# A change to a kernel

A Trainium2 kernel in Tile for eight cores. Each change is traced through the code before it is run; then its result is given, and at the end why.

## The inputs

From the reference program:

~~~python
D_MODEL = 1024
BATCH = 1
SEQ = 512
DEPTH = 1
GRID_W = 64
CTX_LEN = 256
HEAD_DIM = 64
NA_WIDTH = D_MODEL // 2
NA_HEADS = NA_WIDTH // HEAD_DIM
NA_ROWS = 8
NA_COLS = 16
CONV_CH = D_MODEL // 4
CONV_K = 3
FOURIER_WIDTH = D_MODEL - NA_WIDTH - CONV_CH
FOURIER_GROUPS = 4
FOURIER_GROUP_DIM = FOURIER_WIDTH // FOURIER_GROUPS
IN_WIDTH = 3 * NA_WIDTH + 3 * CONV_CH + FOURIER_WIDTH
N_EXPERTS = 16
CAPACITY_FACTOR = 2
EXPERT_HIDDEN = 256 * (-(-8 * D_MODEL // (3 * 256)))
N_MOD = 6
RMS_EPS = 1e-6
NEG_INF = -1e30
kernel_name = 'hybrid_na_conv_fourier_ec_block'
_drawn_inputs = setup_float32
def setup_float32(seed: int = 0) -> dict:
    key = jax.random.key(0)
    ks = jax.random.split(key, 20)
    d = D_MODEL
    nrm = lambda k, shape, s: jax.random.normal(k, shape, jnp.float32) * s
    return {
        'x': nrm(ks[0], (BATCH, SEQ, d), 1.0),
        'c': nrm(ks[1], (BATCH, d), 1.0),
        'ctx': nrm(ks[2], (BATCH, CTX_LEN, d), 1.0),
        'c_ctx': nrm(ks[3], (d,), 1.0),
        'w_mod': nrm(ks[4], (DEPTH, d, N_MOD * d), 0.5 * d ** -0.5),
        'b_mod': nrm(ks[5], (DEPTH, N_MOD * d), 0.02),
        'g_pre_mix': 1.0 + nrm(ks[6], (DEPTH, d), 0.05),
        'g_post_mix': 1.0 + nrm(ks[7], (DEPTH, d), 0.05),
        'g_pre_ffn': 1.0 + nrm(ks[8], (DEPTH, d), 0.05),
        'g_post_ffn': 1.0 + nrm(ks[9], (DEPTH, d), 0.05),
        'w_in': nrm(ks[10], (DEPTH, d, IN_WIDTH), d ** -0.5),
        'rpb': nrm(ks[11], (DEPTH, NA_HEADS, 2 * NA_ROWS - 1, 2 * NA_COLS - 1), 0.1),
        'conv_w': nrm(ks[12], (DEPTH, CONV_K, CONV_CH), CONV_K ** -0.5),
        'g_mix_out': 1.0 + nrm(ks[13], (DEPTH, d), 0.05),
        'w_out': nrm(ks[14], (DEPTH, d, d), d ** -0.5),
        'w_router': nrm(ks[15], (DEPTH, d, N_EXPERTS), d ** -0.5),
        'w_gate': nrm(ks[16], (DEPTH, N_EXPERTS, d, EXPERT_HIDDEN), d ** -0.5),
        'w_up': nrm(ks[17], (DEPTH, N_EXPERTS, d, EXPERT_HIDDEN), d ** -0.5),
        'w_down': nrm(ks[18], (DEPTH, N_EXPERTS, EXPERT_HIDDEN, d), EXPERT_HIDDEN ** -0.5),
    }
def setup_float32(seed=0):
    import zlib
    import numpy as np
    out = dict(_drawn_inputs(seed))
    spreads = {}
    factors = {'g_post_ffn': 3.803, 'rpb': 2.994}
    for name, (base, spread) in spreads.items():
        noise = np.random.default_rng([zlib.crc32(name.encode()), seed]).standard_normal(out[name].shape)
        drawn = base * np.exp(spread * noise) if base else spread * noise
        out[name] = jnp.asarray(drawn.astype(out[name].dtype))
    for name, factor in factors.items():
        out[name] = (out[name] * factor).astype(out[name].dtype)
    return out
def setup_inputs():
    return {k: jnp.asarray(v).astype(jnp.bfloat16) for k, v in setup_float32(0).items()}
~~~

## The kernel

This version passes the check below. Parts that the changes do not touch are left out, as marked.

~~~python
import numpy as np
import concourse.bass as bass
from concourse import mybir
BF = mybir.dt.bfloat16
F32 = mybir.dt.float32
ALU = mybir.AluOpType
ACTF = mybir.ActivationFunctionType
AX = mybir.AxisListType
EPS = 1e-6
TINY = 1e-37
def input_shard_spec():
    a = ("core_a", "core_b", "hbm")
# ... lines 13 to 20 left out
def _constants():
    p = np.arange(128)
    t2, ul, ur = np.meshgrid(np.arange(4), np.arange(16), np.arange(8), indexing="ij")
# ... lines 24 to 32 left out
    cl = p // 8
# ... lines 34 to 47 left out
def kernel(tc, ins, outs):
    import ml_dtypes
    nc = tc.nc
    V, A, T, G, SP = nc.vector, nc.scalar, nc.tensor, nc.gpsimd, nc.sync
# ... lines 52 to 58 left out
    def bc(ap, shape):
        return ap.to_broadcast(shape)
    from contextlib import ExitStack
    es = ExitStack()
    with es:
        ARENA = 54 * 1024
        NS = 37
        RING = es.enter_context(tc.sbuf_pool(name="ring", bufs=1))
        AR = es.enter_context(tc.sbuf_pool(name="arena", bufs=1))
        PS = es.enter_context(tc.psum_pool(name="ps", bufs=1))
        placed = {False: [], True: []}
        def al(name, shape, dt, a, b, top=False):
            size = int(np.prod(shape[1:])) * (4 if dt == F32 else 2)
            size = -(-size // 32) * 32
            off = 0
            for o, s in sorted((o, s) for o, s, pa, pb in placed[top] if not (pb < a or b < pa)):
                if o - off >= size:
                    break
                off = max(off, o + s)
            assert off + size <= (NS * 4096 if top else ARENA), (name, off + size)
            placed[top].append((off, size, a, b))
            if top:
                return RING.tile(list(shape), dt, name=name, tag=name, offset=NS * 4096 - off - size)
            return AR.tile(list(shape), dt, name=name, tag=name, offset=off)
# ... lines 83 to 88 stand in the diff
        gmat = al("gmat", [128, 128], F32, 0, 6)
        epsc = al("epsc", [128, 1], F32, 0, END)
        dmy = al("dmy", [128, 1], F32, 0, END)
        io64 = al("io64", [64, 64], F32, 0, END)
# ... lines 93 to 104 stand in the diff
        vstB = al("vstB", [35, 128], BF, 0, 3)
# ... lines 106 to 110 left out
        xr = al("xr", [128, 6, 1024], BF, 0, 2, top=True)
        w = al("w", [128, 8, 352], BF, 0, 2, top=True)
        cfs = al("cfs", [128, 1024], F32, 0, 4)
        dfts = al("dfts", [64, 64], F32, 0, 4)
        wrb = al("wrb", [128, 8, 16], BF, 0, 4)
# ... lines 116 to 128 stand in the diff
        for g in range(3):
            SP.dma_start(out=w[:, :, 64 * g:64 * g + 64], in_=win[:, :, bass.ds(pid * 64 + 512 * g, 64)])
# ... lines 131 to 136 stand in the diff
        G.dma_start(out=vstB[24:32, 0:64], in_=gm[0:512].rearrange("(r p) -> r p", p=64))
        G.dma_start(out=vstB[24:32, 64:96], in_=gm[512:768].rearrange("(r p) -> r p", p=32))
        G.dma_start(out=vstB[24:32, 96:128], in_=gm[768:1024].rearrange("(r p) -> r p", p=32))
        G.dma_start(out=vstB[32:35, 0:32], in_=ins["conv_w"][0])
        SP.dma_start(out=msk[:], in_=mask_d[:, :].rearrange("p (v f) -> p v f", v=3))
        SP.dma_start(out=dfts[:], in_=dft_d[bass.ds(pid % 2, 1), :, :].rearrange("a p f -> (a p) f"))
        SP.dma_start(out=wrb[:], in_=ins["w_router"][0].rearrange("(t p) e -> p t e", p=128))
        cfd = SP.dma_start(out=cfs[:], in_=cf_d[:, :])
        stream = [cfd]
        def wdma(out, in_):
            d = SP.dma_start(out=out, in_=in_)
            if len(stream) >= 3:
                tc.add_manual_dep(
                    d.ins, stream[-3].ins.name,
# ... lines 151 to 153 left out
            stream.append(d)
        nslot = [0]
        def slot(shape, n=1):
            i = nslot[0]
            nslot[0] += n
            return RING.tile(shape, BF, name=f"wt{i}", tag=f"wt{i}", offset=(i % NS) * 4096)
        wov = ins["w_out"][0]
        wo = slot([128, 8, 1024], 4)
        SP.dma_start(out=wo[0:64], in_=wov[0:512].rearrange("(r p) d -> p r d", p=64))
# ... lines 163 to 167 left out
        def load(store, key, shape, part, view):
# ... lines 169 to 172 left out
            jobs.append(job)
        def pump(upto):
            while jobs and nslot[0] < upto:
                jobs.pop(0)()
        def stream_expert(e):
            gv = ins["w_gate"][0, e].rearrange("(t p) f -> p t f", p=128)
            uv = ins["w_up"][0, e].rearrange("(t p) f -> p t f", p=128)
            dv = ins["w_down"][0, e].rearrange("(t p) d -> p t d", p=128)
# ... lines 181 to 190 left out
                        load(db, (cb, f0 // 8), [128, 8, 256], f1 - f0, dv[:, f0:f1, cb * 256:cb * 256 + 256])
# ... lines 192 to 202 stand in the diff
        V.memset(gmat[96:128, 96:128], 1.0 / 256)
        G.memset(onh[:], 1.0)
# ... lines 205 to 210 stand in the diff
        ex = al("ex", [128, 16], F32, 0, 0)
        A.activation(ex[:], vecc[:], ACTF.Exp, scale=-1.0)
        V.tensor_scalar(ex[:], ex[:], 1.0, None, ALU.add)
        V.reciprocal(ex[:], ex[:])
        sil = al("sil", [128, 16], F32, 0, 0)
        V.tensor_tensor(sil[:], vecc[:], ex[:], ALU.mult)
        s4 = al("s4", [128, 8, 4], BF, 0, 0)
# ... lines 218 to 237 stand in the diff
                T.matmul(pm[:, b, :], wmod[:, k, b * 128:(b + 1) * 128], s4[:, k, :], start=(k == 0), stop=(k == 7))
        pms = al("pms", [128, 6, 4], F32, 0, 0)
# ... lines 240 to 267 stand in the diff
                bc(bmod.unsqueeze(2), [128, 48, 2]), ALU.add)
# ... lines 269 to 274 stand in the diff
            wcl = al("wcl", [128, 8, 128], BF, 1, 3.1, top=True)
# ... lines 276 to 282 stand in the diff
                for kk in range(2):
# ... lines 284 to 304 stand in the diff
            cols = ((0, 128, 0), (128, 256, 0), (256, 352, 0), (64, 192, 1))
            pg = {}
            def project(gi):
                c0, c1, which = cols[gi]
                n = c1 - c0
                pp = ps((128, 256 if which else 512))
                hi, lo, src = (wch, wcl, cT) if which else (wh, wl, xT)
                o0 = 0 if which else c0
                for k in range(8):
# ... lines 314 to 319 stand in the diff
            tC = al("tC", [96, 512], F32, 3.4, 4, top=True)
            qT = al("qT", [64, 512], F32, 3, 4, top=True)
            kT = al("kT", [64, 640], F32, 3, 4, top=True)
            kcT = al("kcT", [64, 256], F32, 3, 4)
            vT = al("vT", [64, 640], F32, 3, 4, top=True)
# ... lines 325 to 330 stand in the diff
            pb = ps((128, 4, 2))
            bias = al("bias", [128, 4], F32, 2, 4)
            for gi, (c0, c1, which) in enumerate(cols):
                for k in range(8):
                    T.matmul(pb[0:c1 - c0, gi, :], w[:, k, c0:c1], shl[:, k, which, :], start=(k == 0), stop=(k == 7))
# ... lines 336 to 341 stand in the diff
            A.copy(R[:, 0:512].rearrange("p (c r) -> p r c", r=8), pr[:].rearrange("p (r c) -> p r c", r=8))
            pr2 = ps((128, 256))
# ... lines 344 to 370 stand in the diff
                T.matmul(p_[:, 0:256], qT[:, b * 128:(b + 1) * 128], kT[:, b * 128:b * 128 + 256], start=True, stop=False)
# ... lines 372 to 429 stand in the diff
            gh = al("gh", [128, 2, 64], F32, 4, 4, top=True)
            V.tensor_tensor(ef[:], ds_[:, 0:2, :], ds_[:, 2:4, :], ALU.add)
            V.tensor_tensor(gh[:], ds_[:, 0:2, :], ds_[:, 2:4, :], ALU.subtract)
            ab = al("ab", [128, 4, 64], F32, 4, 4, top=True)
            V.tensor_tensor(ab[:, 0, :], ef[:, 0, :], ef[:, 1, :], ALU.add)
            V.tensor_tensor(ab[:, 2, :], ef[:, 0, :], ef[:, 1, :], ALU.subtract)
            V.tensor_tensor(ab[:, 1, 0:32], gh[:, 0, 0:32], gh[:, 1, 32:64], ALU.subtract)
# ... lines 437 to 442 stand in the diff
            V.scalar_tensor_tensor(zc[:], zp[:, 2:514], cw[:, 2:3], zc[:], ALU.mult, ALU.add)
# ... lines 444 to 554 stand in the diff
            pa = ps()
            for r in range(8):
                for e in range(2):
# ... lines 558 to 585 stand in the diff
        slr = [al(f"sl{i}", [128, 2, 64], F32, 7, END) for i in range(2)]
        hidr = [al(f"hq{i}", [128, 2, 64], BF, 7, END) for i in range(2)]
        oT = al("oT", [128, 8, 64], BF, 7, END)
        oS = al("oS", [128, 1024], BF, 7, END)
        sgT = al("sgT", [128, 512], BF, 7, END)
        x1t = al("x1t", [64, 1024], F32, 7, END)
        g2t = al("g2t", [64, 1024], F32, 7, END)
        def gate_up(e, ci):
            pgu = ps((128, 2, 2, 64))
            for wi, store in enumerate((gt, ut)):
# ... lines 596 to 616 stand in the diff
# ... lines 617 to 621 left out
            for ci in range(NC):
# ... lines 623 to 625 left out
                if ci == 2:
                    pst = ps((128, 8, 64), BF)
                    for r in range(8):
                        T.transpose(pst[:, r, :], Sg[:, r, :, :].rearrange("p e s -> p (e s)"), idb[0:64, 0:64])
                    V.tensor_copy(sgT[:], pst[:].rearrange("p r t -> p (r t)"))
                    inc = cc.remote_dma_broadcast_einops(SGm[:], sgT[:], remote_sem=cc.sems[0], rearrange="R p (S t) -> S p R t")
# ... lines 632 to 634 left out
            pot = ps((64, 1024), BF)
            for d in range(8):
                T.transpose(pot[:, d * 128:(d + 1) * 128], oT[:, d, :], idb[:])
            V.tensor_copy(oS[0:64, :], pot[:])
            for cb in range(4):
                inc = cc.remote_dma_broadcast_einops(
                    OG[cb][0:64], oS[0:64, cb * 256:cb * 256 + 256], remote_sem=cc.sems[1 + cb], repeat="R p f -> S p R f")
# ... lines 642 to 649 left out
            for cb in range(4):
# ... lines 651 to 655 left out
                inc = cc.remote_dma_broadcast_einops(
                    OG[cb][64:128], oS[64:128, cb * 256:cb * 256 + 256], remote_sem=cc.sems[5 + cb], repeat="R p f -> S p R f")
                cc.wait_inc(cc.sems[5 + cb], inc, acquire=[OG[cb][64:128]])
            fr = al("fr", [64, 1], F32, 7, END)
            ob = al("ob", [64, 1024], BF, 7, END)
            for cb in range(4):
                pF = ps((64, 256))
                for r in range(8):
                    T.matmul(pF[:], SGm[:, r, :], OG[cb][:, r, :], start=(r == 0), stop=(r == 7))
                A.activation(jf[:], pF[:], ACTF.Square, accum_out=fs[:, cb:cb + 1])
                V.tensor_tensor(g2t[:, cb * 256:cb * 256 + 256], pF[:], g2t[:, cb * 256:cb * 256 + 256], ALU.mult)
        O = slot([64, 8, 1024], 4)
        with tc.collective(replica_groups=groups, shared_outs=[O[:]], sems=2) as cc:
            V.tensor_reduce(fr[:], fs[:], AX.X, ALU.add)
            A.activation(fr[:], fr[:], ACTF.Sqrt, bias=epsc[0:64], scale=1.0 / 1024)
            V.reciprocal(fr[:], fr[:])
            for q in range(2):
                sl_ = slice(q * 512, q * 512 + 512)
# ... lines 674 to 682 stand in the diff
            for l in range(8):
                (SP, A)[l % 2].dma_start(out=ov[l][:, :, sl_], in_=O[l * 8:(l + 1) * 8, :, sl_])
~~~

## The check

Each version is built for the chip and then run in the instruction-level simulator with its race detector on. The run must end, and the outputs must be finite and agree with the reference within bounds. A version can fail by a data race, a semaphore race, a deadlock, NaN or inf, wrong values, a read of memory that it has not written, or a refusal by the build. The simulator fills memory that was never written with NaN and refuses most reads of bytes that still belong to an earlier tile. Tile gives a tile its slot at its first write; tiles of one tag take their slots in the order in which the code first writes them, while other ready work may be reordered; a deadlock over slots is found when the kernel is built.

## Change 1, to the kernel above

~~~diff
--- before.py
+++ after.py
@@ -83,6 +83,12 @@
         def ps(shape=(128, 512), dt=F32, acc=False):
             return PS.tile(list(shape), dt, name="ps", tag="acc" if acc else "ps", bufs=1 if acc else 7)
         END = 99
+        bar = tc.no_sync_barrier
+        def warm(n, src):
+            p_ = ps()
+            for _ in range(n):
+                T.matmul(p_[:], idb[:], src, start=True, stop=True)
+            bar()
         idf = al("idf", [128, 128], F32, 0, END)
         idb = al("idb", [128, 128], BF, 0, END)
         ones = al("ones", [128, 128], F32, 0, END)
@@ -93,12 +99,14 @@
         vec = al("vec", [128, 104], F32, 0, 6)
         vecc = al("vecc", [128, 16], F32, 0, 6)
         modall = al("modall", [128, 8, 12], F32, 0, 6)
-        YR = al("YR", [128, 8, 64], F32, 0, 6)
+        YR = al("YR", [128, 8, 64], F32, 0, 5.2)
         G1 = al("G1", [128, 8], F32, 0, END)
         A2 = al("A2", [128, 8], F32, 0, END)
         SH2 = al("SH2", [128, 8], F32, 0, END)
         G2 = al("G2", [128, 8], F32, 0, END)
         x1 = al("x1", [128, 8, 64], F32, 0, END)
+        GA = al("GA", [128, 8], F32, 0, 6)
+        two = al("two", [128, 1], F32, 0, 6)
         wrf = al("wrf", [128, 8, 16], F32, 0, 6)
         vst0 = al("vst0", [16, 128], BF, 0, 0, top=True)
         vstA = al("vstA", [56, 128], BF, 0, 0, top=True)
@@ -116,13 +124,15 @@
         V.memset(vstB[:], 0.0)
         rows = lambda src: src.rearrange("(t p) -> t p", p=128)
         wmv = ins["w_mod"][0].rearrange("(t p) f -> p t f", p=128)
+        G.memset(idf[:], 0.0)
+        G.affine_select(out=idf[:], in_=idf[:], compare_op=ALU.not_equal, fill=1.0, base=0, pattern=[[-1, 128]], channel_multiplier=1)
+        bar()
+        SP.dma_start(out=vst0[0:8, :], in_=rows(ins["c"][0]))
+        A.dma_start(out=vst0[8:16, :], in_=rows(ins["c_ctx"]))
         A.dma_start(out=wmod[:], in_=wmv)
-        SP.dma_start(out=vst0[0:8, :], in_=rows(ins["c"][0]))
-        SP.dma_start(out=vst0[8:16, :], in_=rows(ins["c_ctx"]))
         SP.dma_start(out=rpbs[:], in_=ins["rpb"][0, 0])
         SP.dma_start(out=ohrs[:], in_=ohr_d[:, :].rearrange("d (k p) -> d k p", k=8))
-        A.dma_start(out=xr[:, 0:4, :], in_=ins["x"][0].rearrange("(i p) d -> p i d", p=128))
-        A.dma_start(out=xr[:, 4:6, :], in_=ins["ctx"][0].rearrange("(i p) d -> p i d", p=128))
+        SP.dma_start(out=xr[:, 0:4, :], in_=ins["x"][0].rearrange("(i p) d -> p i d", p=128))
         SP.dma_start(out=vstA[0:48, :], in_=rows(ins["b_mod"][0]))
         SP.dma_start(out=vstA[48:56, :], in_=rows(ins["g_pre_mix"][0]))
         win = ins["w_in"][0].rearrange("(t p) f -> p t f", p=128)
@@ -131,6 +141,7 @@
         SP.dma_start(out=w[:, :, 192:256], in_=win[:, :, bass.ds((pid // 2) * 64 + 2304, 64)])
         for g in range(3):
             SP.dma_start(out=w[:, :, 256 + 32 * g:288 + 32 * g], in_=win[:, :, bass.ds(pid * 32 + 1536 + 256 * g, 32)])
+        SP.dma_start(out=xr[:, 4:6, :], in_=ins["ctx"][0].rearrange("(i p) d -> p i d", p=128))
         for i, nm in enumerate(("g_post_mix", "g_pre_ffn", "g_post_ffn")):
             G.dma_start(out=vstB[8 * i:8 * i + 8, :], in_=rows(ins[nm][0]))
         gm = ins["g_mix_out"][0]
@@ -192,11 +203,11 @@
         stream_expert(0)
         stream_expert(1)
         pump(NS - 15)
-        G.memset(idf[:], 0.0)
-        G.affine_select(out=idf[:], in_=idf[:], compare_op=ALU.not_equal, fill=1.0, base=0, pattern=[[-1, 128]], channel_multiplier=1)
+        V.memset(epsc[:], EPS)
+        A.activation(dmy[:], epsc[:], ACTF.Exp)
         V.tensor_copy(idb[:], idf[:])
-        V.memset(epsc[:], EPS)
         V.memset(ones[:], 1.0 / 1024)
+        V.memset(two[:], 2.0 / 1024)
         V.memset(gmat[:], 0.0)
         V.memset(gmat[0:64, 0:64], 1.0 / 512)
         V.memset(gmat[64:96, 64:96], 1.0 / 256)
@@ -205,6 +216,13 @@
         G.affine_select(out=onh[:], in_=onh[:], compare_op=ALU.is_ge, fill=0.0, base=0, pattern=[[-8, 16]], channel_multiplier=1)
         G.affine_select(out=onh[:], in_=onh[:], compare_op=ALU.is_ge, fill=0.0, base=7, pattern=[[8, 16]], channel_multiplier=-1)
         G.iota(io64[:], pattern=[[1, 64]], base=0, channel_multiplier=0, allow_small_or_imprecise_dtypes=True)
+        natrow = al("natrow", [128, 512], F32, 0, 5.3)
+        natc = al("natc", [128, 8], F32, 0, 5.3)
+        G.iota(natrow[:].rearrange("p (c r) -> p c r", r=8), pattern=[[1, 64], [64, 8]], base=0, channel_multiplier=0, allow_small_or_imprecise_dtypes=True)
+        G.iota(natc[:], pattern=[[8, 8]], base=0, channel_multiplier=0, allow_small_or_imprecise_dtypes=True)
+        eT = al("eT", [128, 8, 48], BF, 0, 0, top=True)
+        V.memset(eT[:], 0.0)
+        bar()
         pvt = ps((128, 16), BF)
         T.transpose(pvt[:], vst0[:], idb[0:16, 0:16])
         V.tensor_copy(vecc[:], pvt[:])
@@ -218,20 +236,22 @@
         sv = sil[:].rearrange("p (c t) -> p t c", c=2)
         V.tensor_copy(s4[:, :, 0:2], sv)
         V.tensor_tensor(s4[:, :, 2:4], sv, s4[:, :, 0:2], ALU.subtract)
+        bar()
         pe_ = ps((128, 8, 31))
         for rk in range(8):
             T.matmul(pe_[:, rk, :], ohrs[:, rk, :], rpbs[:], start=True, stop=True)
-        eT = al("eT", [128, 8, 48], F32, 0, 0, top=True)
-        V.memset(eT[:], 0.0)
         V.tensor_copy(eT[:, :, 8:39], pe_[:])
-        bacc_ = al("bacc", [128, 32, 8], F32, 0, 2, top=True)
-        for cl in range(16):
+        bacc_ = al("bacc", [128, 32, 8], BF, 0, 2, top=True)
+        def shift(cl):
             s = 15 - cl
             src = eT[:, :, s:s + 32].rearrange("p r j -> p j r")
             if cl == 0:
                 V.tensor_scalar(bacc_[:], src, onh[:, 0:1], None, ALU.mult)
             else:
                 V.scalar_tensor_tensor(bacc_[:], src, onh[:, cl:cl + 1], bacc_[:], ALU.mult, ALU.add)
+        for cl in range(8):
+            shift(cl)
+        bar()
         pm = ps((128, 6, 4))
         for b in range(6):
             for k in range(8):
@@ -240,28 +260,28 @@
         V.tensor_copy(pms[:], pm[:])
         modl = al("modl", [128, 6, 2], F32, 0, 1)
         V.tensor_tensor(modl[:], pms[:, :, 0:2], pms[:, :, 2:4], ALU.add)
+        bar()
         Y = al("Y", [128, 512], F32, 3, 5)
         with tc.collective(replica_groups=groups, shared_outs=[modall[:], YR[:]], sems=2) as cc:
             inc = cc.remote_dma_broadcast_einops(
                 modall[:], modl[:].rearrange("p b c -> p (b c)"), remote_sem=cc.sems[0], repeat="R p f -> S p R f")
             cc.wait_inc(cc.sems[0], inc, acquire=[modall[:]])
-            natrow = al("natrow", [128, 512], F32, 0, 5)
-            natc = al("natc", [128, 8], F32, 0, 5)
-            G.iota(natrow[:].rearrange("p (c r) -> p c r", r=8), pattern=[[1, 64], [64, 8]], base=0, channel_multiplier=0, allow_small_or_imprecise_dtypes=True)
-            G.iota(natc[:], pattern=[[8, 8]], base=0, channel_multiplier=0, allow_small_or_imprecise_dtypes=True)
+            for cl in range(8, 16):
+                shift(cl)
             pvt = ps((128, 56), BF)
             T.transpose(pvt[:], vstA[:], idb[0:56, 0:56])
             V.tensor_copy(vec[:, 0:56], pvt[:])
             bmod, gpre = vec[:, 0:48], vec[:, 48:56]
+            bar()
             xT = al("xT", [128, 8, 512], BF, 1, 3.4, top=True)
             cT = al("cT", [128, 8, 256], BF, 1, 3.1, top=True)
             junk = al("junk", [128, 1024], BF, 1, 2, top=True)
-            junk2 = al("junk2", [128, 1024], BF, 1, 2, top=True)
             for k in range(8):
                 pt = ps((128, 512), BF)
                 for i in range(4):
                     T.transpose(pt[:, i * 128:(i + 1) * 128], xr[:, i, k * 128:(k + 1) * 128], idb[:])
                 (A.copy if k % 2 else V.tensor_copy)(xT[:, k, :].rearrange("p (c r) -> p r c", r=8), pt[:].rearrange("p (r c) -> p r c", r=8))
+            bar()
             mod = al("mod", [128, 48, 2], F32, 1, 4)
             V.tensor_tensor(
                 mod[:], modall[:].rearrange("p r (b c) -> p (r b) c", c=2),
@@ -269,6 +289,7 @@
             a1 = al("a1", [128, 2, 8], F32, 1, 2, top=True)
             for c in range(2):
                 V.scalar_tensor_tensor(a1[:, c, :], mod[:, 8:16, c], 1.0, gpre, ALU.add, ALU.mult)
+            bar()
             wh = al("wh", [128, 8, 352], BF, 1, 3.4, top=True)
             wl = al("wl", [128, 8, 352], BF, 1, 3.4, top=True)
             wch = al("wch", [128, 8, 128], BF, 1, 3.1, top=True)
@@ -276,7 +297,6 @@
             for k in range(8):
                 A.activation(wh[:, k, :], w[:, k, :], ACTF.Copy, scale=a1[:, 0, k:k + 1])
                 V.scalar_tensor_tensor(wl[:, k, :], w[:, k, :], a1[:, 0, k:k + 1], wh[:, k, :], ALU.mult, ALU.subtract)
-            for k in range(8):
                 G.tensor_scalar(wch[:, k, :], w[:, k, 64:192], a1[:, 1, k:k + 1], None, ALU.mult)
             for k in range(0, 8, 2):
                 pt = ps((128, 2, 256), BF)
@@ -284,21 +304,20 @@
                     for i in range(2):
                         T.transpose(pt[:, kk, i * 128:(i + 1) * 128], xr[:, 4 + i, (k + kk) * 128:(k + kk + 1) * 128], idb[:])
                 V.tensor_copy(cT[:, k:k + 2, :], pt[:])
+            bar()
             ss = al("ss", [128, 6], F32, 1, 2, top=True)
             rs = al("rs", [128, 6], F32, 1, 2, top=True)
             R = al("R", [128, 768], F32, 1, 3.4, top=True)
-            for i in range(4):
+            for i in range(6):
                 A.activation(junk[:], xr[:, i, :], ACTF.Square, accum_out=ss[:, i:i + 1])
             for k in range(8):
                 V.scalar_tensor_tensor(wcl[:, k, :], w[:, k, 64:192], a1[:, 1, k:k + 1], wch[:, k, :], ALU.mult, ALU.subtract)
-            for i in range(4, 6):
-                V.scalar_tensor_tensor(junk2[:], xr[:, i, :], 1.0, xr[:, i, :], ALU.mult, ALU.mult, accum_out=ss[:, i:i + 1])
-            A.activation(rs[:], ss[:], ACTF.Sqrt, bias=epsc[:], scale=1.0 / 1024)
-            A.activation(dmy[:], rs[:, 0:1], ACTF.Exp, scale=0.0)
-            V.reciprocal(rs[:], rs[:])
             shl = al("shl", [128, 8, 2, 2], BF, 1, 2, top=True)
             V.tensor_copy(shl[:, :, :, 0], mod[:, 0:8, :])
             V.tensor_tensor(shl[:, :, :, 1], mod[:, 0:8, :], shl[:, :, :, 0], ALU.subtract)
+            A.activation(rs[:], ss[:], ACTF.Sqrt, bias=epsc[:], scale=1.0 / 1024)
+            A.activation(dmy[:], rs[:, 0:1], ACTF.Exp, scale=0.0)
+            bar()
             BB = al("BB", [128, 3, 256], BF, 2, 4)
             V.tensor_tensor(
                 BB[:], bc(bacc_[:].rearrange("p j r -> p (j r)").unsqueeze(1), [128, 3, 256]), msk[:], ALU.add)
@@ -314,6 +333,7 @@
                     T.matmul(pp[0:n, :], hi[:, k, o0:o0 + n], src[:, k, :], start=(k == 0), stop=False)
                     T.matmul(pp[0:n, :], lo[:, k, o0:o0 + n], src[:, k, :], start=False, stop=(k == 7))
                 pg[gi] = pp
+                bar()
             tA = al("tA", [128, 512], F32, 3, 3.1, top=True)
             tD = al("tD", [128, 256], F32, 3.1, 3.2, top=True)
             tB = al("tB", [128, 512], F32, 3.2, 3.3, top=True)
@@ -325,6 +345,7 @@
             vcT = al("vcT", [64, 256], F32, 3, 4)
             fT = al("fT", [64, 512], F32, 3, 4, top=True)
             project(0)
+            project(3)
             for t in (kT, vT):
                 G.memset(t[:, 0:64], 0.0)
                 G.memset(t[:, 576:640], 0.0)
@@ -336,6 +357,9 @@
             for gi, (c0, c1, which) in enumerate(cols):
                 n = c1 - c0
                 V.tensor_reduce(bias[0:n, gi:gi + 1], pb[0:n, gi, :], AX.X, ALU.add)
+            bar()
+            project(1)
+            V.reciprocal(rs[:], rs[:])
             pr = ps()
             for i in range(4):
                 T.matmul(pr[:, i * 128:(i + 1) * 128], bc(rs[:, i:i + 1], [128, 128]), idf[:], start=True, stop=True)
@@ -344,27 +368,31 @@
             for i in range(2):
                 T.matmul(pr2[:, i * 128:(i + 1) * 128], bc(rs[:, 4 + i:5 + i], [128, 128]), idf[:], start=True, stop=True)
             A.copy(R[:, 512:768], pr2[:])
+            bar()
+            project(2)
             V.tensor_tensor(tA[:], pg[0][:], R[:, 0:512], ALU.mult)
+            A.activation(kT[:, 64:576], tA[64:128, :], ACTF.Identity, bias=bias[64:128, 0:1])
             V.tensor_scalar(qT[:], tA[0:64, :], bias[0:64, 0:1], 0.125, ALU.add, ALU.mult)
-            A.activation(kT[:, 64:576], tA[64:128, :], ACTF.Identity, bias=bias[64:128, 0:1])
-            project(3)
             V.tensor_tensor(tD[:], pg[3][:], R[:, 512:768], ALU.mult)
             V.tensor_scalar(kcT[:], tD[0:64, :], bias[0:64, 3:4], None, ALU.add)
             A.activation(vcT[:], tD[64:128, :], ACTF.Identity, bias=bias[64:128, 3:4])
-            project(1)
             V.tensor_tensor(tB[:], pg[1][:], R[:, 0:512], ALU.mult)
             V.tensor_scalar(vT[:, 64:576], tB[0:64, :], bias[0:64, 1:2], None, ALU.add)
             A.activation(
                 fT[:].rearrange("p (r c) -> p c r", r=8), tB[64:128, :].rearrange("p (c r) -> p c r", r=8),
                 ACTF.Identity, bias=bias[64:128, 1:2])
-            xm = al("xm", [128, 8, 64], BF, 3, 5)
+            bar()
+            V.tensor_tensor(tC[:], pg[2][0:96, :], R[0:96, 0:512], ALU.mult)
+            xm = al("xm", [128, 8, 64], BF, 3, END)
             G.tensor_copy(xm[:], xT[:, :, bass.ds(pid * 64, 64)])
+            G.tensor_copy(wrf[:], wrb[:])
             pvt = ps((128, 35), BF)
             T.transpose(pvt[:], vstB[:], idb[0:35, 0:35])
             V.tensor_copy(vec[:, 56:91], pvt[:])
             gpost, gpf, gpo = (vec[:, 56 + 8 * i:64 + 8 * i] for i in range(3))
             gmx = vec[:, 80:88]
             cw = vec[0:32, 88:91]
+            bar()
             pS = []
             for b in range(4):
                 p_ = ps()
@@ -372,58 +400,76 @@
                 T.matmul(p_[:, 0:256], idb[:], BB[:, (0, 1, 1, 2)[b], :], start=False, stop=True)
                 T.matmul(p_[:, 256:512], qT[:, b * 128:(b + 1) * 128], kcT[:], start=True, stop=True)
                 pS.append(p_)
-            project(2)
             pv = ps((128, 7, 64))
             for jx in range(5):
                 T.transpose(pv[:, jx, :], vT[:, jx * 128:(jx + 1) * 128], idf[0:64, 0:64])
             for jx in range(2):
                 T.transpose(pv[:, 5 + jx, :], vcT[:, jx * 128:(jx + 1) * 128], idf[0:64, 0:64])
-            vk = al("vk", [128, 7, 64], F32, 3.4, 4)
-            sS = []
-            for b in range(4):
-                mx = al(f"mx{b}", [128, 1], F32, 3, 4)
-                V.tensor_reduce(mx[:], pS[b][:], AX.X, ALU.max, negate=True)
-                sm = al(f"sm{b}", [128, 1], F32, 3, 4)
-                t = al(f"sS{b}", [128, 512], F32, 3.3, 4, top=True)
-                A.activation(t[:], pS[b][:], ACTF.Exp, bias=mx[:], accum_out=sm[:])
-                V.reciprocal(sm[:], sm[:])
-                V.tensor_scalar(t[:], t[:], sm[:], None, ALU.mult)
-                sS.append(t)
-                if b == 0:
-                    V.tensor_copy(vk[:], pv[:])
-                    V.tensor_tensor(tC[:], pg[2][0:96, :], R[0:96, 0:512], ALU.mult)
             pd = ps((128, 4, 64))
             for a in range(4):
                 T.matmul(pd[:, a, :], fT[:, a * 128:(a + 1) * 128], dfts[:], start=True, stop=True)
-            pna = ps((64, 512), acc=True)
-            def attend(b):
-                pT = ps()
-                for c in range(4):
-                    T.transpose(pT[:, c * 128:(c + 1) * 128], sS[b][:, c * 128:(c + 1) * 128], idf[:])
-                sT = al(f"sT{b}", [128, 512], F32, 4, 4, top=True)
-                (A.copy if b % 2 else V.tensor_copy)(sT[:], pT[:])
-                return sT
-            def values(b, sT):
-                for c, vi in enumerate((b, b + 1, 5, 6)):
-                    T.matmul(pna[:, b * 128:(b + 1) * 128], vk[:, vi, :], sT[:, c * 128:(c + 1) * 128], start=(c == 0), stop=(c == 3))
-            sTs = [attend(0), attend(1)]
-            values(0, sTs[0])
-            sTs.append(attend(2))
-            values(1, sTs[1])
-            sTs.append(attend(3))
-            values(2, sTs[2])
+            bar()
             bgS = al("bgS", [32, 512], F32, 3.6, 4, top=True)
             cgS = al("cgS", [32, 512], F32, 3.6, 4, top=True)
             uS = al("uS", [32, 512], F32, 3.6, 4, top=True)
-            G.tensor_scalar(bgS[:], tC[0:32, :], bias[0:32, 2:3], None, ALU.add)
+            zp = al("zp", [32, 514], F32, 3.6, 4, top=True)
             A.activation(cgS[:], tC[32:64, :], ACTF.Identity, bias=bias[32:64, 2:3])
             A.activation(uS[:], tC[64:96, :], ACTF.Identity, bias=bias[64:96, 2:3])
-            zp = al("zp", [32, 514], F32, 3.6, 4, top=True)
             G.memset(zp[:, 0:1], 0.0)
             G.memset(zp[:, 513:514], 0.0)
             G.tensor_tensor(
                 zp[:, 1:513].rearrange("p (r c) -> p c r", r=8), cgS[:].rearrange("p (c r) -> p c r", r=8),
                 uS[:].rearrange("p (c r) -> p c r", r=8), ALU.mult)
+            G.tensor_scalar(bgS[:], tC[0:32, :], bias[0:32, 2:3], None, ALU.add)
+            vk = al("vk", [128, 7, 64], F32, 3.4, 4)
+            sS, mx, sm = [], [], []
+            for b in range(4):
+                mx.append(al(f"mx{b}", [128, 1], F32, 3, 4))
+                sm.append(al(f"sm{b}", [128, 1], F32, 3, 4))
+                sS.append(al(f"sS{b}", [128, 512], F32, 3.3, 4, top=True))
+            def top(b):
+                V.tensor_reduce(mx[b][:], pS[b][:], AX.X, ALU.max, negate=True)
+                A.activation(sS[b][:], pS[b][:], ACTF.Exp, bias=mx[b][:], accum_out=sm[b][:])
+                bar()
+            def norm(b):
+                V.reciprocal(sm[b][:], sm[b][:])
+                V.tensor_scalar(sS[b][:], sS[b][:], sm[b][:], None, ALU.mult)
+                bar()
+            pna = ps((64, 512), acc=True)
+            sTs = [al(f"sT{b}", [128, 512], F32, 4, 4, top=True) for b in range(4)]
+            pTs = {}
+            def attend(b):
+                pT = pTs[b] = ps()
+                for c in range(4):
+                    T.transpose(pT[:, c * 128:(c + 1) * 128], sS[b][:, c * 128:(c + 1) * 128], idf[:])
+                bar()
+            def evac(b):
+                (V.tensor_copy if b == 0 else A.copy)(sTs[b][:], pTs[b][:])
+                bar()
+            def values(b):
+                for c, vi in enumerate((b, b + 1, 5, 6)):
+                    T.matmul(pna[:, b * 128:(b + 1) * 128], vk[:, vi, :], sTs[b][:, c * 128:(c + 1) * 128], start=(c == 0), stop=(c == 3))
+                bar()
+            top(0)
+            V.tensor_copy(vk[:], pv[:])
+            top(1)
+            norm(0)
+            attend(0)
+            top(2)
+            norm(1)
+            evac(0)
+            attend(1)
+            top(3)
+            norm(2)
+            evac(1)
+            values(0)
+            attend(2)
+            norm(3)
+            evac(2)
+            values(1)
+            attend(3)
+            evac(3)
+            values(2)
             ds_ = al("ds", [128, 4, 64], F32, 4, 4, top=True)
             V.tensor_copy(ds_[:], pd[:])
             ef = al("ef", [128, 2, 64], F32, 4, 4, top=True)
@@ -437,6 +483,11 @@
             V.tensor_tensor(ab[:, 1, 32:64], gh[:, 0, 32:64], gh[:, 1, 0:32], ALU.add)
             V.tensor_tensor(ab[:, 3, 0:32], gh[:, 0, 0:32], gh[:, 1, 32:64], ALU.add)
             V.tensor_tensor(ab[:, 3, 32:64], gh[:, 0, 32:64], gh[:, 1, 0:32], ALU.subtract)
+            pf = ps((32, 4, 128))
+            for t2 in range(4):
+                T.matmul(pf[:, t2, :], ab[:, t2, 0:32], cfs[:, t2 * 128:(t2 + 1) * 128], start=True, stop=False)
+                T.matmul(pf[:, t2, :], ab[:, t2, 32:64], cfs[:, 512 + t2 * 128:512 + (t2 + 1) * 128], start=False, stop=True)
+            bar()
             zc = al("zc", [32, 512], F32, 3.6, 4, top=True)
             V.tensor_scalar(zc[:], zp[:, 0:512], cw[:, 0:1], None, ALU.mult)
             V.scalar_tensor_tensor(zc[:], zp[:, 1:513], cw[:, 1:2], zc[:], ALU.mult, ALU.add)
@@ -444,111 +495,152 @@
             V.tensor_tensor(
                 Y[64:96, :].rearrange("p (c r) -> p c r", r=8), bgS[:].rearrange("p (c r) -> p c r", r=8),
                 zc[:].rearrange("p (r c) -> p c r", r=8), ALU.mult)
-            pf = ps((32, 4, 128))
-            for t2 in range(4):
-                T.matmul(pf[:, t2, :], ab[:, t2, 0:32], cfs[:, t2 * 128:(t2 + 1) * 128], start=True, stop=False)
-                T.matmul(pf[:, t2, :], ab[:, t2, 32:64], cfs[:, 512 + t2 * 128:512 + (t2 + 1) * 128], start=False, stop=True)
             A.copy(
                 Y[96:128, :].rearrange("p (l t r) -> p t l r", t=4, r=8),
                 pf[:].rearrange("p t (l r) -> p t l r", r=8))
-            values(3, sTs[3])
+            values(3)
             V.tensor_copy(Y[0:64, :], pna[:])
             A.activation(dmy[:], sTs[3][:, 0:1], ACTF.Sqrt, scale=0.0, bias=epsc[:])
-            pump(10 ** 6)
+            bar()
+            pump(NS)
             inc = cc.remote_dma_broadcast_einops(YR[:], Y[:], remote_sem=cc.sems[1], rearrange="R p (S t) -> S p R t")
             cc.wait_inc(cc.sems[1], inc, acquire=[YR[:]])
         HG = al("HG", [64, 8, 1024], BF, 5, 6)
         AF = al("AF", [64, 8, 2], F32, 5, 7)
         with tc.collective(replica_groups=groups, shared_outs=[AF[:], HG[:]], sems=2) as cc:
-            V.tensor_tensor(G1[:], mod[:, 16:24, 0], gpost, ALU.mult)
-            V.scalar_tensor_tensor(A2[:], mod[:, 32:40, 0], 1.0, gpf, ALU.add, ALU.mult)
-            V.tensor_copy(SH2[:], mod[:, 24:32, 0])
-            V.tensor_tensor(G2[:], mod[:, 40:48, 0], gpo, ALU.mult)
-            G.tensor_copy(wrf[:], wrb[:])
-            pc = ps((64, 16))
-            for d in range(8):
-                T.matmul(pc[:], bc(SH2[:, d:d + 1], [128, 64]), wrf[:, d, :], start=(d == 0), stop=(d == 7))
-            shr = al("shr", [64, 16], F32, 5, 5)
-            V.tensor_copy(shr[:], pc[:])
-            sq = al("sq", [128, 8, 64], F32, 5, 5)
-            sr = al("sr", [128, 64], F32, 5, 5)
-            rg = al("rg", [128, 64], F32, 5, 5)
-            yn = al("yn", [128, 8, 64], F32, 5, 5)
-            yhl = al("yhl", [128, 2, 8, 64], BF, 5, 5)
             def ot(v):
                 return bc(v.unsqueeze(1), [128, 8, 64])
             def od(v):
                 return bc(v.unsqueeze(2), [128, 8, 64])
-            def rstd(mat):
-                V.tensor_reduce(sr[:], sq[:].rearrange("p r t -> p t r"), AX.X, ALU.add)
-                pq = ps((128, 64))
-                T.matmul(pq[:], mat[:], sr[:], start=True, stop=True)
-                A.activation(rg[:], pq[:], ACTF.Sqrt, bias=epsc[:])
-                V.reciprocal(rg[:], rg[:])
-            A.activation(sq[:], YR[:], ACTF.Square)
-            V.tensor_tensor(yn[:], YR[:], od(gmx), ALU.mult)
-            rstd(gmat)
-            V.tensor_tensor(yn[:], yn[:], ot(rg[:]), ALU.mult)
-            A.copy(yhl[:, 0], yn[:])
-            V.tensor_tensor(yhl[:, 1], yn[:], yhl[:, 0], ALU.subtract)
-            mt = al("mt", [128, 8, 512], BF, 5, 6)
+            V.tensor_tensor(G1[:], mod[:, 16:24, 0], gpost, ALU.mult)
+            V.scalar_tensor_tensor(A2[:], mod[:, 32:40, 0], 1.0, gpf, ALU.add, ALU.mult)
+            V.tensor_tensor(GA[:], G1[:], A2[:], ALU.mult)
+            V.tensor_copy(SH2[:], mod[:, 24:32, 0])
+            V.tensor_tensor(G2[:], mod[:, 40:48, 0], gpo, ALU.mult)
+            xA = al("xA", [128, 8, 64], F32, 5, 5.2)
+            xsq = al("xsq", [128, 8, 64], F32, 5, 5.1)
+            V.tensor_tensor(xA[:], xm[:], od(A2[:]), ALU.mult)
+            A.activation(xsq[:], xm[:], ACTF.Square)
+            pc = ps((64, 16))
+            for d in range(8):
+                T.matmul(pc[:], bc(SH2[:, d:d + 1], [128, 64]), wrf[:, d, :], start=(d == 0), stop=(d == 7))
+            shr = al("shr", [64, 16], F32, 5, 6)
+            A.copy(shr[:], pc[:])
+            px_ = ps((64, 16))
+            for d in range(8):
+                T.matmul(px_[:], xA[:, d, :], wrf[:, d, :], start=(d == 0), stop=(d == 7))
+            xr_ = al("xAwr", [64, 16], F32, 5, 6)
+            A.copy(xr_[:], px_[:])
+            def colsum(src, col):
+                p_ = ps((64, 1))
+                for d in range(8):
+                    T.matmul(p_[:], src[:, d, :], col, start=(d == 0), stop=(d == 7))
+                return p_
+            p_ = colsum(xsq, ones[:, 0:1])
+            sxx = al("sxx", [64, 1], F32, 5, 6)
+            A.copy(sxx[:], p_[:])
+            xAT = al("xAT", [64, 1024], F32, 5, 6)
+            for q in range(2):
+                p_ = ps((64, 512))
+                for dd in range(4):
+                    T.transpose(p_[:, dd * 128:(dd + 1) * 128], xA[:, 4 * q + dd, :], idf[:])
+                A.copy(xAT[:, q * 512:q * 512 + 512], p_[:])
             natd = al("natd", [128, 1], F32, 4, 5)
             pt64 = ps((64, 1))
             T.matmul(pt64[:], natrow[0:1, 0:64], ones[0:1, 0:1], start=True, stop=True)
             for hh in range(2):
                 A.activation(natd[hh * 64:hh * 64 + 64, 0:1], pt64[:], ACTF.Copy, scale=1024.0)
             V.tensor_scalar(natc[:], natc[:], natd[:, 0:1], None, ALU.add)
+            bar()
+            warm(12, wo[:, 0, 0:512])
+            sq = al("sq", [128, 8, 64], F32, 5.15, 5.45)
+            sr = al("sr", [128, 64], F32, 5.15, 5.2)
+            rgr = al("rgr", [128, 64], F32, 5.15, 5.3)
+            yn = al("yn", [128, 8, 64], F32, 5.15, 5.3)
+            yhl = al("yhl", [128, 2, 8, 64], BF, 5.15, 5.3)
+            A.activation(sq[:], YR[:], ACTF.Square)
+            V.tensor_tensor(yn[:], YR[:], od(gmx), ALU.mult)
+            V.tensor_reduce(sr[:], sq[:].rearrange("p r t -> p t r"), AX.X, ALU.add)
+            pq = ps((128, 64))
+            T.matmul(pq[:], gmat[:], sr[:], start=True, stop=True)
+            A.activation(rgr[:], pq[:], ACTF.Sqrt, bias=epsc[:])
+            V.reciprocal(rgr[:], rgr[:])
+            bar()
+            warm(7, wo[:, 0, 0:512])
+            V.tensor_tensor(yn[:], yn[:], ot(rgr[:]), ALU.mult)
+            A.copy(yhl[:, 0], yn[:])
+            V.tensor_tensor(yhl[:, 1], yn[:], yhl[:, 0], ALU.subtract)
+            bar()
+            mt = al("mt", [128, 8, 512], BF, 5.2, 6)
             for r in range(8):
                 V.tensor_scalar(mt[:, r, :], natrow[:], natc[:, r:r + 1], -TINY, ALU.is_lt, ALU.mult)
-            po = ps((128, 8, 64))
-            for d in range(8):
-                for h in range(2):
+            po = ps((128, 8, 64), acc=True)
+            for h in range(2):
+                for d in range(8):
                     for r in range(8):
-                        T.matmul(po[:, d, :], wo[:, r, d * 128:(d + 1) * 128], yhl[:, h, r, :], start=(r == 0 and h == 0), stop=(r == 7 and h == 1))
+                        T.matmul(
+                            po[:, d, :], wo[:, r, d * 128:(d + 1) * 128], yhl[:, h, r, :],
+                            start=(r == 0 and h == 0 and d == 0), stop=(r == 7 and h == 1 and d == 7))
+            bar()
+            pump(NS + 4)
+            uA = al("uA", [128, 8, 64], F32, 5.4, 5.5)
+            ux = al("ux", [128, 8, 64], F32, 5.4, 5.5)
+            usq = al("usq", [128, 8, 64], F32, 5.4, 5.5)
             A.activation(sq[:], po[:], ACTF.Square)
             V.tensor_tensor(x1[:], po[:], od(G1[:]), ALU.mult)
-            rstd(ones)
-            V.tensor_tensor(x1[:], x1[:], ot(rg[:]), ALU.mult)
-            V.tensor_tensor(x1[:], x1[:], xm[:], ALU.add)
-            A.activation(sq[:], x1[:], ACTF.Square)
-            h2 = al("h2", [128, 8, 64], F32, 5, 5)
-            V.tensor_tensor(h2[:], x1[:], od(A2[:]), ALU.mult)
-            V.tensor_reduce(sr[:], sq[:].rearrange("p r t -> p t r"), AX.X, ALU.add)
+            V.tensor_tensor(uA[:], x1[:], od(A2[:]), ALU.mult)
+            A.activation(usq[:], x1[:], ACTF.Square)
+            V.tensor_tensor(ux[:], x1[:], xm[:], ALU.mult)
+            bar()
+            spo = colsum(sq, ones[:, 0:1])
+            rg = al("rg", [64, 1], F32, 5.4, END)
+            A.activation(rg[:], spo[:], ACTF.Sqrt, bias=epsc[0:64])
+            suu = colsum(usq, ones[:, 0:1])
             pl = ps((64, 16))
             for d in range(8):
-                T.matmul(pl[:], h2[:, d, :], wrf[:, d, :], start=(d == 0), stop=(d == 7))
-            pq1 = ps((64, 1))
-            T.matmul(pq1[:], sr[:], ones[:, 0:1], start=True, stop=True)
-            pq = ps((128, 64))
-            T.matmul(pq[:], ones[:], sr[:], start=True, stop=True)
-            rc1 = al("rc1", [64, 1], F32, 5, 5)
-            A.activation(rc1[:], pq1[:], ACTF.Sqrt, bias=epsc[0:64])
-            A.activation(rg[:], pq[:], ACTF.Sqrt, bias=epsc[:])
+                T.matmul(pl[:], uA[:, d, :], wrf[:, d, :], start=(d == 0), stop=(d == 7))
+            sux = colsum(ux, two[:, 0:1])
+            bar()
+            pUT = []
+            for q in range(2):
+                p_ = ps((64, 512))
+                for dd in range(4):
+                    T.transpose(p_[:, dd * 128:(dd + 1) * 128], uA[:, 4 * q + dd, :], idf[:])
+                pUT.append(p_)
+            bar()
+            ms = al("ms", [64, 1], F32, 5.6, 6)
+            rc1 = al("rc1", [64, 1], F32, 5.6, 6)
+            lg = al("lg", [64, 16], F32, 5.6, 6)
+            lm = al("lm", [64, 1], F32, 5.6, 6)
+            aff = al("aff", [64, 16], F32, 5, 6)
+            ls = al("ls", [64, 1], F32, 5.6, 6)
+            V.reciprocal(rg[:], rg[:])
+            V.tensor_copy(lm[:], sux[:])
+            V.scalar_tensor_tensor(ms[:], suu[:], rg[:], lm[:], ALU.mult, ALU.add)
+            V.scalar_tensor_tensor(ms[:], ms[:], rg[:], sxx[:], ALU.mult, ALU.add)
+            A.activation(rc1[:], ms[:], ACTF.Sqrt, bias=epsc[0:64])
             A.activation(dmy[0:64], rc1[:], ACTF.Exp, scale=0.0)
+            V.scalar_tensor_tensor(lg[:], pl[:], rg[:], xr_[:], ALU.mult, ALU.add)
             V.reciprocal(rc1[:], rc1[:])
-            lg = al("lg", [64, 16], F32, 5, 5)
-            V.scalar_tensor_tensor(lg[:], pl[:], rc1[:], shr[:], ALU.mult, ALU.add)
-            lm = al("lm", [64, 1], F32, 5, 5)
+            V.scalar_tensor_tensor(lg[:], lg[:], rc1[:], shr[:], ALU.mult, ALU.add)
             V.tensor_reduce(lm[:], lg[:], AX.X, ALU.max, negate=True)
-            aff = al("aff", [64, 16], F32, 5, 6)
-            ls = al("ls", [64, 1], F32, 5, 5)
+            bar()
             A.activation(aff[:], lg[:], ACTF.Exp, bias=lm[:], accum_out=ls[:])
-            V.reciprocal(rg[:], rg[:])
+            y2 = al("y2", [64, 1024], F32, 5.6, 6)
+            hm = al("hm", [64, 1024], BF, 5.6, 6)
+            V.scalar_tensor_tensor(y2[:, 0:512], pUT[0][:], rg[:], xAT[:, 0:512], ALU.mult, ALU.add)
             V.reciprocal(ls[:], ls[:])
             V.tensor_scalar(aff[:], aff[:], ls[:], None, ALU.mult)
+            bar()
             inc = cc.remote_dma_broadcast_einops(AF[:], aff[:], remote_sem=cc.sems[0], rearrange="R p (S e) -> S p R e")
             cc.wait_inc(cc.sems[0], inc, acquire=[AF[:]])
-            V.tensor_tensor(h2[:], h2[:], ot(rg[:]), ALU.mult)
-            h2b = al("h2b", [128, 8, 64], BF, 5, 5)
-            V.tensor_tensor(h2b[:], h2[:], od(SH2[:]), ALU.add)
-            ph = ps((64, 1024), BF)
-            for d in range(8):
-                T.transpose(ph[:, d * 128:(d + 1) * 128], h2b[:, d, :], idb[:])
-            hm = al("hm", [64, 1024], BF, 5, 6)
-            A.copy(hm[:], ph[:])
+            A.activation(hm[:, 0:512], y2[:, 0:512], ACTF.Copy, scale=rc1[:])
+            V.scalar_tensor_tensor(y2[:, 512:1024], pUT[1][:], rg[:], xAT[:, 512:1024], ALU.mult, ALU.add)
+            A.activation(hm[:, 512:1024], y2[:, 512:1024], ACTF.Copy, scale=rc1[:])
             A.activation(dmy[0:64], ls[:], ACTF.Silu, scale=0.0)
             inc = cc.remote_dma_broadcast_einops(HG[:], hm[:], remote_sem=cc.sems[1], repeat="R p f -> S p R f")
             cc.wait_inc(cc.sems[1], inc, acquire=[HG[:]])
+            bar()
             acol = al("acol", [128, 8], F32, 6, 6)
             for e in range(2):
                 A.copy(acol[e * 64:(e + 1) * 64, :], AF[:, :, e])
@@ -558,28 +650,37 @@
                     T.matmul(
                         pa[e * 64:(e + 1) * 64, r * 64:(r + 1) * 64], bc(AF[:, r, e:e + 1], [64, 64]), idf[0:64, 0:64],
                         start=True, stop=True)
+            bar()
+            warm(16, mt[:, 0, :])
             rank = al("rank", [128, 8], F32, 6, 6)
             jk = al("jk", [128, 512], BF, 6, 6)
             for r in range(8):
                 V.scalar_tensor_tensor(
                     jk[:], pa[:], acol[:, r:r + 1], mt[:, r, :], ALU.subtract, ALU.is_gt, accum_out=rank[:, r:r + 1])
             rk2 = al("rk2", [64, 2, 8], F32, 6, 6)
-            S = al("S", [64, 8, 2, 64], BF, 6, 6)
+            S = al("S", [64, 2, 8, 64], BF, 6, 7)
+            xsT = al("xsT", [128, 2, 8, 64], BF, 6, END)
+            Sg = al("Sg", [64, 8, 2, 64], BF, 6, 7)
+            def select(e):
+                V.tensor_tensor(
+                    S[:, e], bc(io64[:].unsqueeze(1), [64, 8, 64]), bc(rk2[:, e, :].unsqueeze(2), [64, 8, 64]), ALU.is_equal)
+            def gather(e):
+                px = ps((128, 8, 64))
+                for d in range(8):
+                    for r in range(8):
+                        T.matmul(px[:, d, :], HG[:, r, d * 128:(d + 1) * 128], S[:, e, r, :], start=(r == 0), stop=(r == 7))
+                V.tensor_tensor(xsT[:, e], px[:], od(SH2[:]), ALU.add)
+                bar()
+            V.tensor_copy(rk2[:, 0, :], rank[0:64, :])
+            select(0)
+            A.copy(rk2[:, 1, :], rank[64:128, :])
+            select(1)
+            bar()
+            gather(0)
             for e in range(2):
-                A.copy(rk2[:, e, :], rank[e * 64:(e + 1) * 64, :])
-                V.tensor_tensor(
-                    S[:, :, e, :], bc(io64[:].unsqueeze(1), [64, 8, 64]), bc(rk2[:, e, :].unsqueeze(2), [64, 8, 64]), ALU.is_equal)
-            xsT = al("xsT", [128, 8, 128], BF, 6, END)
-            for q in range(2):
-                px = ps((128, 4, 128))
-                for dd in range(4):
-                    d = 4 * q + dd
-                    for r in range(8):
-                        T.matmul(px[:, dd, :], HG[:, r, d * 128:(d + 1) * 128], S[:, r, :, :].rearrange("p e s -> p (e s)"), start=(r == 0), stop=(r == 7))
-                (A.copy if q else V.tensor_copy)(xsT[:, 4 * q:4 * q + 4, :], px[:])
-            Sg = al("Sg", [64, 8, 2, 64], BF, 6, 7)
-            for e in range(2):
-                G.tensor_tensor(Sg[:, :, e, :], S[:, :, e, :], bc(AF[:, :, e].unsqueeze(2), [64, 8, 64]), ALU.mult)
+                G.tensor_tensor(Sg[:, :, e, :], S[:, e], bc(AF[:, :, e].unsqueeze(2), [64, 8, 64]), ALU.mult)
+            gather(1)
+        pump(10 ** 6)
         OG = [al(f"OG{cb}", [128, 8, 256], BF, 7, END) for cb in range(4)]
         SGm = al("SGm", [128, 8, 64], BF, 7, END)
         hid1 = al("hid1", [128, 22, 64], BF, 7, END)
@@ -596,21 +697,26 @@
                 t = store[e, ci]
                 for f in range(2):
                     for k in range(8):
-                        T.matmul(pgu[:, wi, f, :], t[:, k, f * 128:(f + 1) * 128], xsT[:, k, e * 64:(e + 1) * 64], start=(k == 0), stop=(k == 7))
+                        T.matmul(pgu[:, wi, f, :], t[:, k, f * 128:(f + 1) * 128], xsT[:, e, k, :], start=(k == 0), stop=(k == 7))
             sl = slr[ci % 2]
             A.activation(sl[:], pgu[:, 0], ACTF.Silu)
             hid = hidr[ci % 2][:] if e == 0 else hid1[:, 2 * ci:2 * ci + 2, :]
             V.tensor_tensor(hid, sl[:], pgu[:, 1], ALU.mult)
             return hid
         def token_rows(q):
+            sl_ = slice(q * 512, q * 512 + 512)
+            p0 = ps((64, 512), BF)
             p1 = ps((64, 512))
             p2 = ps((64, 512))
             for dd in range(4):
                 d = 4 * q + dd
-                T.transpose(p1[:, dd * 128:(dd + 1) * 128], x1[:, d, :], idf[:])
-                T.matmul(p2[:, dd * 128:(dd + 1) * 128], bc(G2[:, d:d + 1], [128, 64]), idf[:], start=True, stop=True)
-            A.copy(x1t[:, q * 512:(q + 1) * 512], p1[:])
-            A.copy(g2t[:, q * 512:(q + 1) * 512], p2[:])
+                c_ = slice(dd * 128, dd * 128 + 128)
+                T.transpose(p0[:, c_], xm[:, d, :], idb[:])
+                T.transpose(p1[:, c_], x1[:, d, :], idf[:])
+                T.matmul(p2[:, c_], bc(G2[:, d:d + 1], [128, 64]), idf[:], start=True, stop=True)
+            A.copy(x1t[:, sl_], p0[:])
+            V.scalar_tensor_tensor(x1t[:, sl_], p1[:], rg[:], x1t[:, sl_], ALU.mult, ALU.add)
+            A.copy(g2t[:, sl_], p2[:])
         with tc.collective(replica_groups=groups, shared_outs=[t[:] for t in OG] + [SGm[:]], sems=9) as cc:
             pD0 = ps((128, 8, 64), acc=True)
             def down0(ci, hid):
@@ -674,9 +780,6 @@
                 V.scalar_tensor_tensor(ob[:, sl_], g2t[:, sl_], fr[:], x1t[:, sl_], ALU.mult, ALU.add)
                 inc = cc.remote_dma_broadcast_einops(O[:, :, sl_], ob[:, sl_], remote_sem=cc.sems[q], repeat="R p f -> S p R f")
                 cc.wait_inc(cc.sems[q], inc, acquire=[O[:, :, sl_]])
-        global PK
-        PK = [(t, max(o + z for o, z, _, _ in placed[t])) for t in placed]
-        print("PEAK", PK)
         ov = outs[0][0].rearrange("(r R l) d -> l r R d", r=8, R=8)
         for q in range(2):
             sl_ = slice(q * 512, q * 512 + 512)
~~~

### Trace

1. The diff, in order.
 - `bar = tc.no_sync_barrier` and `warm` (matmuls into a `ps` tile that nothing reads).
 - `YR` ends at 5.2. New `GA`, `two`.
 - `idf` is built first; the `vst0`/`xr` loads change queue or place.
 - `natrow`/`natc` move to the prologue. `eT`, `bacc_` become BF. `shift` is split 8 + 8 around the first exchange.
 - `junk2` goes. `project` order becomes 0, 3, 1, 2; `V.reciprocal(rs[:], rs[:])` moves later.
 - Attention becomes `top`/`norm`/`attend`/`evac`/`values`. `xm` lives to END.
 - `pump(10 ** 6)` becomes `pump(NS)`, `pump(NS + 4)`, `pump(10 ** 6)`.
 - Second collective: new algebra with `xA`, `xAT`, `uA`; `po` on tag `acc` with one start; `hm` without `SH2`.
 - `S`, `xsT` are re-laid; `gather` adds `SH2`. `token_rows` rescales `x1`. The PEAK print goes.

2. Bias table. `shift(cl)` for 8..15 reads `eT`, a top tile of lifetime (0,0), inside phase 1. Is a phase-1 top tile written first? `xT` is first written after `pvt`, `vec` and a `bar()`, all later than the loop. The BF accumulation looks lossy, but `onh` leaves one nonzero column per partition, so each sum has one bf16 `rpb` value plus zeros. It is exact.

3. `ps` slots (7). Order: pg0, pg3, pb, pg1, pr, pr2, pg2. That is exactly seven, with pg0 read only after pg2's matmuls. pb is drained by the bias reduces, pr and pr2 by A.copy. The eighth, `pvt`, comes after `tA` has read pg0. Then pS0..3, pv, pd make seven with pvt. pT0 follows pvt's copy, pT1 follows `top(0)`, pT2 `top(1)`, pT3 `top(2)`, pf `top(3)`. Each earlier holder's last read is printed before the new first write, so neither a free pool nor a rotation jams.

4. Ordering barriers against address reuse. `G.memset(t[:, 0:64], 0.0)` on `kT`/`vT` stands before a `bar()`, while `rs` (top, lifetime 1 to 2) is read by the `pr` matmuls after it. If kT covered rs, the memset would wait for a read that must come later. Offsets, supposing `wmod`, `rpbs`, `ohrs` and `msk` on top (their lines are left out): xr 16448..28736, w to 34368, eT to 35136, bacc to 35648; xT 0..8192, cT to 12288, junk to 14336, a1 to 14400, ss, rs 14432..14464. In phase 3: tA 12288..14336, tD 14336..15360, qT 15360..17408, kT 17408..19968, vT to 22528. rs lies under tD, first written after `pr`.
 Supposing none of them on top: rs sits at 96, under tA at 0..2048, and kT begins at 5120. In both layouts tA and tD shield rs, and kT falls on xr, whose reads ended earlier.

5. The rest of the top arena, first layout. tB and tC at 8192..10240 (tB read before `bar()`, tC written after). bgS, cgS, uS at 0..6144 over xT, whose last reads are `project(2)` and `G.tensor_copy(xm...)`, before a bar. zp 10240..12320, sS0 12320..14368, sS1..3 24576..30720, sT0 6144..8192, sT1..3 30720..36864. R ends at 54080, below the 15 slots = 61440 bytes kept free by `pump(NS - 15)`. No weight tile is touched.

6. Weight ring. `pump(NS)` stops at slot 36; slots 22..36 lie over top tiles whose last read, `sTs[3]`, precedes its `bar()`. `pump(NS + 4)` gives 37..40, the bytes of `wo` (slots 0..3). Both `warm(.., wo[:, 0, 0:512])` and the 128 `po` matmuls come before it. `pump(10 ** 6)` does wait for later `gate_up` reads: can a barrier cut that off? The last `bar()` is in `gather(1)`, above the pump, and none is printed after it. No cycle from this.

7. `po` is [128, 8, 64] F32 = 2048 bytes, one bank, on `acc`. Only h=0, d=0, r=0 has start. Does d=1, r=0 add to stale data? The Trainium skill's PSUM page says a first matmul's flag clears the written bits of the whole bank on the quadrants written, here all four, and a later matmul overwrites where the bit is clear. d=1..7 therefore overwrite first and add from r=1 on; the h=1 pass adds. `acc` order pna, po, pD0: pna is copied to Y before po, po is read by `sq` and `x1` before pD0.

8. Algebra. `x1` = po·G1, so the true row is rg·x1 + x. Mean square = rg²·suu + rg·sux + sxx, with `two` = 2/1024 supplying the cross term. The code forms (suu·rg + lm)·rg + sxx: equal. Logits: (pl·rg + xA·wr)·rc1 + shr, equal to the old projection of the normalised row. `rg` is [64,1], and tokens lie on partitions in all these products. `spo` is read by ACT before `V.reciprocal(rg[:], rg[:])`, an ordinary tracked dependence.

9. `hm` = (uAᵀ·rg + xAT)·rc1 lacks SH2. Each expert has 512·2/16 = 64 places, and S is one-hot by rank, so px is one row and `V.tensor_tensor(xsT[:, e], px[:], od(SH2[:]), ALU.add)` restores the shift. An empty place would have zero Sg weight. `gate_up` uses `xsT[:, e, k, :]`, matching [128, 2, 8, 64]; Sg reads `S[:, e]` as [64, 8, 64], also matching. `token_rows` gives x + rg·x1, which restores what x1 formerly held.

10. Operand legality. Each VectorE instruction has at most one PSUM tensor: `suu` with lm, `pl` with xr_, `pUT` with xAT, `px` with SH2, `p1` with x1t; `sux` is first copied to lm. GpSimd touches only SBUF. p0 is BF for a BF transpose, p1 F32 for F32. `warm` writes one bank from BF operands.

11. Second-collective slots: spo, suu, pl, sux, pUT0, pUT1 are six; pa is the seventh. The `warm` tile after it needs spo's slot, read by the `rg` Sqrt much earlier. Closed.

12. Arena lifetimes in program order. xsq (to 5.1) is read by colsum before sq (5.15). xA (to 5.2) is read by px_ and the xAT transposes before mt. YR (to 5.2) is read by sq and yn before mt. natrow, natc, yhl (to 5.3) are finished before uA (5.4). uA (to 5.5) is read by pl and pUT before ms and y2 (5.6). `mod` (to 4) is read at the start of phase 5, before xA is written and in the same barrier section; whether HG's claim meets it depends on left-out offsets, and the reads stood in that place before.

13. Space at 5.2, non-top, in bytes: constants and vectors 7776 (with YR and x1), natrow and natc 2080, xm 1024, HG 16384, AF and aff 128, xA 2048, xAT 4096, small 160, sq 2048, sr and rgr 512, yn and yhl 4096, mt 8192: 48544 of 55296. At 6: about 49.4 KB, by the same sum without YR and sq but with y2, hm, jk, S, xsT, Sg. The limit is 6 KB or so away. First-fit gaps depend on left-out lines; an estimated layout puts mt's end near 52.2 KB. This remains open but favourable.

14. Engines and semaphores. Exchanges keep the same `sems` and wait pairs; no increment moves to another semaphore. The two `vst0` loads on different queues write disjoint rows, both tracked before the transpose.

15. Weighing. No certain fault was found. The riskiest new access is the kT memset fenced away from the `rs` reads, closed by tA/tD taking rs's bytes; next is the single start in `po`, closed by the whole-bank clear. What remains is arena fragmentation (H) or a barrier-made slot cycle (D) through left-out tiles. The forecast is a pass.

Verdict before the run: it passes the check (chance of passing: 84 in 100).

### Result

The version passed the check.

## Why change 1 passed

A near version deadlocked:

~~~text
concourse.bass_interp.DeadlockException: Deadlock detected!
Tile sr_911 (needed by I-917, InstTensorReduce from kernel.py::563) is waiting for a slot of tag 'sr' (without tag= or offset=, a tile's tag is its name) of pool 'arena' (bufs=1); live tiles on the bytes of that tag's free slots: shr_852, sxx_874, xAwr_863.
If tiles on the same bytes must be live at the same time, give one of them other bytes, for example with offset= or a larger ring window.
Core 0, ins I-919, InstMatmult from kernel.py::565 deadlocked waiting for instruction I-917, InstTensorReduce from kernel.py::563 to complete in instruction I-919
[cut]
~~~

From that version to this one:

~~~diff
--- before.py
+++ after.py
@@ -525,10 +525,10 @@
             for d in range(8):
                 T.matmul(pc[:], bc(SH2[:, d:d + 1], [128, 64]), wrf[:, d, :], start=(d == 0), stop=(d == 7))
-            shr = al("shr", [64, 16], F32, 5, 5)
+            shr = al("shr", [64, 16], F32, 5, 6)
             A.copy(shr[:], pc[:])
             px_ = ps((64, 16))
             for d in range(8):
                 T.matmul(px_[:], xA[:, d, :], wrf[:, d, :], start=(d == 0), stop=(d == 7))
-            xr_ = al("xAwr", [64, 16], F32, 5, 5)
+            xr_ = al("xAwr", [64, 16], F32, 5, 6)
             A.copy(xr_[:], px_[:])
             def colsum(src, col):
@@ -538,7 +538,7 @@
                 return p_
             p_ = colsum(xsq, ones[:, 0:1])
-            sxx = al("sxx", [64, 1], F32, 5, 5)
+            sxx = al("sxx", [64, 1], F32, 5, 6)
             A.copy(sxx[:], p_[:])
-            xAT = al("xAT", [64, 1024], F32, 5, 5)
+            xAT = al("xAT", [64, 1024], F32, 5, 6)
             for q in range(2):
                 p_ = ps((64, 512))
@@ -594,5 +594,5 @@
             bar()
             spo = colsum(sq, ones[:, 0:1])
-            rg = al("rg", [64, 1], F32, 5, END)
+            rg = al("rg", [64, 1], F32, 5.4, END)
             A.activation(rg[:], spo[:], ACTF.Sqrt, bias=epsc[0:64])
             suu = colsum(usq, ones[:, 0:1])
@@ -609,10 +609,10 @@
                 pUT.append(p_)
             bar()
-            ms = al("ms", [64, 1], F32, 5, 5)
-            rc1 = al("rc1", [64, 1], F32, 5, 5)
-            lg = al("lg", [64, 16], F32, 5, 5)
-            lm = al("lm", [64, 1], F32, 5, 5)
+            ms = al("ms", [64, 1], F32, 5.6, 6)
+            rc1 = al("rc1", [64, 1], F32, 5.6, 6)
+            lg = al("lg", [64, 16], F32, 5.6, 6)
+            lm = al("lm", [64, 1], F32, 5.6, 6)
             aff = al("aff", [64, 16], F32, 5, 6)
-            ls = al("ls", [64, 1], F32, 5, 5)
+            ls = al("ls", [64, 1], F32, 5.6, 6)
             V.reciprocal(rg[:], rg[:])
             V.tensor_copy(lm[:], sux[:])
~~~

The near version broke at results computed before the exchanged `YR` is read: `shr`, `xAwr` and `sxx`. `xAT` is computed there too. They are written ahead of `warm(12, wo[:, 0, 0:512])`, yet read only near the end, in the two `lg` lines, the second `ms` line and the `y2` lines.

`al` reuses bytes when two lifetimes do not intersect: `if not (pb < a or b < pa)`. In the near version these tiles were declared `5, 5`, which ends before `sr` at `5.15, 5.2`. So `al` was free to give `sr` their bytes, and the message shows that it took those of three: `sr_911` waits on the live `shr_852`, `sxx_874`, `xAwr_863`.

Their releases need the `ms` and `lg` reads. Those need `suu`, `rg` and `pl`, hence `po`, `yhl`, `rgr` and the matmul `I-919` on `sr`, which waits for `I-917`, the reduce that writes `sr`. The cycle closes.

Here the four tiles are declared `5, 6`, so `al` keeps `sr`, `sq`, `yn` and `mt` off their bytes. The repair also moves the lifetimes of `rg`, `ms`, `rc1`, `lg`, `lm` and `ls`; the message names none of them, and no run shown separates their part. The deciding rule comes from the code and the message: a declared lifetime must reach the last read wherever that read depends on a tile that could otherwise get the bytes, since Tile holds the bytes until then. `xAT` had the same short lifetime, but the message does not name it. Whether it alone would have deadlocked was not run.

On a chip. No chip run of this version is shown, and a pass in the simulator leaves that open.

The trace in hindsight. The forecast was right. Two statements in it are false. Step 1 says that the `project` order becomes 0, 3, 1, 2, but it was 0, 3, 1, 2 before the change as well; only the places of the calls move. Step 13 describes its second sum as the first one without `YR` and `sq` and with six more tiles, which would be 57760 bytes, above the limit; its figure holds only because `natrow`, `natc`, `xA`, `sr`, `rgr`, `yn` and `yhl` have also ended by 6. Step 12 came nearest to the deciding point, but its list covers `xsq`, `xA`, `YR`, `natrow`, `natc`, `yhl` and `uA`, and leaves out `shr`, `xAwr`, `sxx` and `xAT`, the only tiles with a lifetime from 5 that are computed before `sr` is and read after `po`. Step 15 therefore ranked the `kT` memset as riskiest instead.

The recount of step 13 gives 48544 and 49376 bytes of 55296. Steps 4, 6, 12 and 13 leaned on left-out lines. The pass settles the doubts about first-fit gaps, about `HG` against `mod`, and about a barrier-made slot cycle.

To carry over. When work is hoisted ahead of a dependent chain in a kernel that places tiles by hand-written lifetimes, check for every hoisted result that its declared end covers its last read, and that no tile on the path to that read can be given its bytes.
